# A change to a kernel

A Trainium2 kernel in Tile. Each change is traced through the code before it is run; then its result is given, and at the end why.

## The inputs

From the reference program:

~~~python
D_MODEL = 1024
BATCH = 1
SEQ = 512
DEPTH = 2
CHUNK = 64
D_MIX = D_MODEL
D_ATTN = D_MIX // 2
D_RG = D_MIX // 4
D_S5 = D_MIX - D_ATTN - D_RG
ATTN_HEAD_DIM = 64
ATTN_HEADS = D_ATTN // ATTN_HEAD_DIM
N_PREV_CHUNKS = 8
BAND = (N_PREV_CHUNKS + 1) * CHUNK
REL_CLIP = 128
RG_CONV_WIDTH = 4
RG_BLOCKS = 4
RG_BLOCK_DIM = D_RG // RG_BLOCKS
RG_C = 8.0
S5_GROUP_DIM = 16
S5_GROUPS = D_S5 // S5_GROUP_DIM
S5_STATE = 64
D_IN = 3 * D_ATTN + 2 * D_RG + D_S5
FFN_DIM = 2816
N_EXPERTS = 8
TOP_K = 2
EXPERT_DIM = 2816
EXPERT_BLOCK = 128
N_DENSE = (DEPTH + 1) // 2
N_MOE = DEPTH // 2
EPS = 1e-6
kernel_name = "hybrid_chunk_attn_rglru_s5_moe"
_first_inputs = setup_inputs
_narrow_inputs = setup_inputs
~~~

The reference program's inputs, by name, type and shape:

~~~text
x: float32 [1, 512, 1024]
norm_mix_g: float32 [2, 1024]
w_in: float32 [2, 1024, 2304]
attn_rel_bias: float32 [2, 8, 257]
rg_conv_w: float32 [2, 4, 256]
rg_conv_b: float32 [2, 256]
rg_wx: float32 [2, 4, 64, 64]
rg_bx: float32 [2, 256]
rg_wa: float32 [2, 4, 64, 64]
rg_ba: float32 [2, 256]
rg_lambda: float32 [2, 256]
s5_a_re: float32 [2, 16, 64]
s5_a_im: float32 [2, 16, 64]
s5_log_dt: float32 [2, 16]
s5_b_re: float32 [2, 16, 64, 16]
s5_b_im: float32 [2, 16, 64, 16]
s5_c_re: float32 [2, 16, 16, 64]
s5_c_im: float32 [2, 16, 16, 64]
s5_d: float32 [2, 256]
s5_w_glu: float32 [2, 256, 256]
g_group: float32 [2, 1024]
w_out: float32 [2, 1024, 1024]
norm_ffn_g: float32 [2, 1024]
ffn_w1: float32 [1, 1024, 2816]
ffn_w3: float32 [1, 1024, 2816]
ffn_w2: float32 [1, 2816, 1024]
moe_router: float32 [1, 1024, 8]
moe_w1: float32 [1, 8, 1024, 2816]
moe_w3: float32 [1, 8, 1024, 2816]
moe_w2: float32 [1, 8, 2816, 1024]
final_norm_g: float32 [1024]
~~~

## The kernel

This version passes the check below. Parts that the changes do not touch are left out, as marked.

~~~python
import math
from contextlib import ExitStack
import numpy as np
import concourse.bass as bass
import concourse.tile as tile
from concourse import mybir
from concourse.bass import ds
from concourse._compat import with_exitstack
F32 = mybir.dt.float32
F16 = mybir.dt.float16
I32 = mybir.dt.int32
U32 = mybir.dt.uint32
AF = mybir.ActivationFunctionType
OP = mybir.AluOpType
SP = mybir.EngineType.SP
S = 512
D = 1024
NB = S // 128
KD = D // 128
H = 8
FF = 2816
NF = FF // 128
NE = 8
NG = 16
WS = 1024.0
AS = 16.0
GS = 4.0
QS = 0.25
VS = 16.0
PS = 1024.0
OS = VS * PS
OUT_S = 1.0 / (WS * AS)
EPS = 1e-6
PAIRS = [(0, 7), (1, 6), (2, 5), (3, 4)]
VARS = [[(248, 64), (288, 56), (330, 72)],
# ... lines 36 to 38 left out
NV = 3
NP_ = len(PAIRS)
TOP = [max(n[i] for n in VARS[p]) for i in range(2) for p in range(NP_)]
CAPS = TOP[:4] + TOP[:3:-1]
LOW = [min(n[i] for n in VARS[p]) for i in range(2) for p in range(NP_)]
KEPT = [q for q in range(NE) if q % NP_ < NP_ - 1]
BASE = [sum(TOP[i] for i in KEPT if i < q) for q in range(NE)]
OVB = sum(TOP[q] for q in KEPT)
NI = 336
# ... lines 48 to 61 left out
AHEAD = 4
HI_AHEAD = 6
RAW_BUFS = 8
GEN_BUFS = 5
FETCH0 = 4
WH_BUFS = 8
WL_BUFS = 6
T4_BUFS = 24
T2_BUFS = 12
MAXOV = _max_overflow_blocks()
ZROW = OVB + 128 * MAXOV
ROWS = ZROW + 128
ORDER = [(
# ... lines 75 to 87 left out
UNIT = {"pu.": 4, "px.": 6, "pg.": 8, "q.": 10, "k.": 11}
# ... lines 89 to 91 left out
def tile_trunk(ctx: ExitStack, tc: tile.TileContext, a: dict, out: bass.AP, dbg=None, upto=99):
    nc = tc.nc
    dbg = dbg or {}
    V, A, P, T, SY = nc.vector, nc.scalar, nc.gpsimd, nc.tensor, nc.sync
    cpool = ctx.enter_context(tc.tile_pool(name="cpool", bufs=1))
    smp = ctx.enter_context(tc.tile_pool(name="smp", bufs=4))
    early = ctx.enter_context(ExitStack())
    t4p = early.enter_context(tc.tile_pool(name="t4p", bufs=T4_BUFS))
    t2p = early.enter_context(tc.tile_pool(name="t2p", bufs=T2_BUFS))
    psp = ctx.enter_context(tc.tile_pool(name="psp", bufs=8, space=bass.MemoryType.PSUM))
    drp = ctx.enter_context(tc.tile_pool(name="drp", bufs=1, space=bass.MemoryType.DRAM))
    ctx.enter_context(tc.manual_schedule())
    def t4(shape, dt=F32, name="t"):
        return t4p.tile(shape, dt, tag="t4", name=name)
    def t2(shape, dt=F32, name="s"):
        return t2p.tile(shape, dt, tag="t2", name=name)
    def bank(shape=None, name="ps"):
        return psp.tile(shape or [128, 512], F32, tag="b", name=name)
    def sm(cols, dt=F32, name="sm", bufs=4, tag=None):
        return smp.tile([128, cols], dt, tag=tag or f"sm{name}{cols}", name=name, bufs=bufs)
    def dump(name, ap):
        if name in dbg:
            P.dma_start(dbg[name], ap)
    xt = [cpool.tile([128, D], F32, name=f"x{b}") for b in range(NB)]
    cst = cpool.tile([128, a["cst"].shape[1]], F32, name="cst")
# ... lines 117 to 123 left out
    s5p = cpool.tile([128, 3, 16], F32, name="s5p")
    rgp = cpool.tile([128, 2, 2, 8], F32, name="rgp")
    gcol = cpool.tile([128, 2, 2, 2], F32, name="gcol")
    pcn = cpool.tile([128, 3, 16], F32, name="pcn")
# ... lines 128 to 130 left out
    def load_gain(key, ap, q=A):
        gb[key] = t4([128, D], name=f"g{key}")
        q.dma_start(gb[key], bass.AP(tensor=ap.tensor, offset=ap.offset, ap=[[0, 128], [1, D]]))
# ... lines 134 to 138 left out
    def late_loads():
        A.dma_start(rgp, a["rgp"])
        A.dma_start(gcol, a["gcol"])
        A.dma_start(cst[:, 128:], a["cst"][:, 128:])
    units = []
    raws = [cpool.tile([128, 1024], F32, name=f"raw{i}") for i in range(RAW_BUFS)]
    whs = [cpool.tile([128, 1024], F16, name=f"wh{i}") for i in range(WH_BUFS)]
    wls = [cpool.tile([128, 1024], F16, name=f"wl{i}") for i in range(WL_BUFS)]
    W = Ctx()
    W.n_dma = W.n_hi = W.n_lo = W.pos = W.base = 0
    def w_add(src, n, to=None):
        for o in range(0, n, 1024):
            units.append((src, o, min(1024, n - o), to))
    def w_pump(most=1 << 30):
        while W.n_dma < min(most, len(units)) and W.n_dma - W.n_lo < RAW_BUFS:
            src, o, n, _ = units[W.n_dma]
            SY.dma_start(w_raw(W.n_dma), src(o, n) if callable(src) else src[:, o:o + n])
            W.n_dma += 1
    def w_raw(u):
        return raws[u % RAW_BUFS][:, :units[u][2]]
    def w_hi():
        u = W.n_hi
        if units[u][3] is None:
            A.activation(whs[u % WH_BUFS][:, :units[u][2]], w_raw(u), AF.Copy, scale=WS)
        W.n_hi += 1
# ... lines 164 to 173 left out
        V.scalar_tensor_tensor(lo, w_raw(u), WS, h, op0=OP.mult, op1=OP.subtract)
        W.n_lo += 1
        w_pump()
    def w_ahead(n, nh=0):
        def ok(u, last):
            return u < min(last, len(units)) and units[u][3] is None and u < W.n_dma
        while ok(W.n_lo, min(W.pos + n, W.base + WL_BUFS)):
            w_lo()
        while ok(W.n_hi, min(W.pos + nh, W.base + WH_BUFS)):
            w_hi()
    def w_take(n=1, ahead=AHEAD, hi=HI_AHEAD):
        W.base = W.pos
        w_ahead(n - 1 + ahead, n - 1 + hi)
        r = range(W.pos, W.pos + n)
        assert W.n_lo >= W.pos + n
        W.pos += n
        return [(whs[u % WH_BUFS], wls[u % WL_BUFS]) for u in r]
    def w_get():
        return w_take()[0]
    def w_to(dst):
        assert W.n_lo == W.pos and units[W.n_lo][3] is not None
        w_lo(dst)
        W.pos += 1
        W.base = W.pos
# ... lines 198 to 214 left out
    w_pump()
    def rsqrt_col(ss, n, inv, tagn):
        v = sm(n, name="rv")
        P.tensor_scalar(v, ss, inv, EPS, op0=OP.mult, op1=OP.add)
        y = sm(n, name=f"rw{tagn}")
        P.tensor_tensor(y, v, pcn[:, 0, 0:n], op=OP.pow)
        return y
    def mul(o, x, y, e=None):
        (e or V).tensor_tensor(o, x, y, op=OP.mult)
    def add(o, x, y, e=None):
        (e or V).tensor_tensor(o, x, y, op=OP.add)
    def sub(o, x, y, e=None):
        (e or V).tensor_tensor(o, x, y, op=OP.subtract)
    tcount = [0]
    def tv(n, dt=F32):
        tcount[0] += 1
        return smp.tile([128, n], dt, tag=f"tv{n}_{dt}", name=f"tv{tcount[0]}", bufs=18)
    RND = 12582912.0
    def fma(o, x, c, y, n):
        t = tv(n)
        P.tensor_scalar(t, x, c, None, op0=OP.mult)
        add(o, t, y, P)
    def horner(x, coef, last, n):
        y = tv(n)
        P.tensor_scalar(y, x, coef[0], coef[1], op0=OP.mult, op1=OP.add)
        for c in coef[2:]:
            mul(y, y, x, P)
            P.tensor_scalar(y, y, c, None, op0=OP.add)
        if last is not None:
            mul(y, y, last, P)
        return y
    def vexp(o, x, n):
        P.tensor_tensor(o, pcn[:, 1, 0:n], x, op=OP.pow)
    def vrcp(o, x, n):
        P.tensor_tensor(o, x, pcn[:, 2, 0:n], op=OP.pow)
    def vround(k):
        P.tensor_scalar(k, k, RND, None, op0=OP.add)
        P.tensor_scalar(k, k, RND, None, op0=OP.subtract)
# ... lines 253 to 293 left out
    NP = 16
    are, aim, ldt = s5p[:, 0], s5p[:, 1], s5p[:, 2]
    pc = cpool.tile([128, 16, NP], F32, name="pc")
    dt_, ex, sn, cs, a_re, a_im, f_re, f_im, r8, c8, s8 = (pc[:, i] for i in range(11))
    sp4 = cpool.tile([128, 2, 2, 2], F32, name="sp4")
    rgh = cpool.tile([128, 2, 2, 2], F32, name="rgh")
    sp_xr, sp_yi = tv(NP), tv(NP)
    def small_params():
        vexp(dt_, ldt, NP)
        mul(sp_xr, are, dt_, P)
        mul(sp_yi, aim, dt_, P)
# ... lines 305 to 341 left out
        P.tensor_scalar(z, lv, 0.0, None, op0=OP.max)
        P.tensor_scalar(ng, lv, 0.0, None, op0=OP.min)
# ... lines 344 to 346 left out
        P.tensor_scalar(d2, z, 2.0, None, op0=OP.add)
# ... lines 348 to 351 left out
        P.tensor_scalar(lv, lv, 0.0, None, op0=OP.max)
# ... lines 353 to 357 left out
    def cmul(o_re, o_im, x_re, x_im, y_re, y_im, tmp, e):
        t1, t2 = tmp
        mul(t1, x_re, y_re, e)
        mul(t2, x_im, y_im, e)
        sub(o_re, t1, t2, e)
        mul(t1, x_re, y_im, e)
        mul(t2, x_im, y_re, e)
        add(o_im, t1, t2, e)
    def s5_prep(l):
        Z = Ctx()
# ... lines 368 to 393 left out
        def a1(e=V):
            Z.wb = [t4([128, 8, 8, 16], name=f"wb{i}") for i in range(2)]
            tm = [t4([128, 8, 8, 16], name=f"wbt{i}") for i in range(2)]
            cmul(Z.wb[0], Z.wb[1], big(Z.bb[:, 0]), big(Z.bb[:, 1]), pwb(0, 0), pwb(1, 0), tm, e)
        def a2(e=P):
            Z.ca = [t4([128, 8, 8, 16], name=f"ca{i}") for i in range(2)]
            t1, t2_ = [t4([128, 8, 8, 16], name=f"cat{i}") for i in range(2)]
            cr, ci = Z.bc[:, :, 2], Z.nci
            mul(t1, big(cr), pwb(0, 1), e)
            mul(t2_, big(ci), pwb(1, 1), e)
            add(Z.ca[0], t1, t2_, e)
            mul(t1, big(ci), pwb(0, 1), e)
            mul(t2_, big(cr), pwb(1, 1), e)
            sub(Z.ca[1], t1, t2_, e)
        def a3(e=P):
# ... lines 409 to 411 left out
            E = Z.E
# ... lines 413 to 432 left out
        def a4():
            Z.wbT = [t4([128, 8, 128], name=f"wbT{i}") for i in range(2)]
            for i in range(2):
                for h in range(2):
                    ps = bank([128, 4, 128])
                    for q in range(4):
                        T.transpose(ps[:, q], Z.wb[i][:, 4 * h + q].rearrange("p s c -> p (s c)"), ident)
                    A.activation(Z.wbT[i][:, 4 * h:4 * h + 4], ps, AF.Copy)
            Z.wb = None
# ... lines 442 to 460 left out
        def a6():
            Z.wt = [t4([128, 8, 128], name=f"wt{i}") for i in range(2)]
            for i in range(2):
                P.memset(Z.wt[i], 0.0)
        def a7():
            for i in range(2):
                for k in range(8):
                    A.dma_start(Z.wt[i][16 * k:16 * k + 16, :, 16 * (7 - k):128],
                                Z.K[i][:, :, 0:k + 1].rearrange("p g l c -> p g (l c)"))
            Z.K = None
        Z.steps = [a0, a1, a2, a3, a4, a5, a6, a7]
        return Z
    def mm3(ps, wh, wl, xh, xl, start, stop):
        T.matmul(ps, wh, xh, start=start, stop=False)
        T.matmul(ps, wh, xl, start=False, stop=False)
        T.matmul(ps, wl, xh, start=False, stop=stop)
    def mm3t(ps, xh, xl, wh, wl, start, stop):
        T.matmul(ps, xh, wh, start=start, stop=False)
        T.matmul(ps, xh, wl, start=False, stop=False)
        T.matmul(ps, xl, wh, start=False, stop=stop)
    def split_ps(h, lo, ps, scale):
        A.activation(h, ps, AF.Copy, scale=scale)
        V.scalar_tensor_tensor(lo, ps, scale, h, op0=OP.mult, op1=OP.subtract)
    def norm1(b, g):
        ss = sm(1, name="ss")
        u = t4([128, D], name="u")
        A.activation(u, xt[b], AF.Square, accum_out=ss)
        r = rsqrt_col(ss, 1, 1.0 / D, "n")
        V.scalar_tensor_tensor(u, xt[b], r, g, op0=OP.mult, op1=OP.mult)
        return u
    def norm2(b, u, uh, ul):
        for hf in range(2):
            ps = bank([128, 4, 128])
            for q in range(4):
                T.transpose(ps[:, q], u[:, (4 * hf + q) * 128:(4 * hf + q + 1) * 128], ident)
            split_ps(uh[hf][:, :, b * 128:(b + 1) * 128], ul[hf][:, :, b * 128:(b + 1) * 128], ps, AS)
    def alloc_u(name):
        return [t4([128, 4, 512], F16, name=f"{name}{i}") for i in range(2)]
    def mixer(l, Z, side, n1, n2, u0, n3=lambda b: None):
        st = Ctx()
        uh, ul = alloc_u("uh"), alloc_u("ul")
        us_d = drp.tile([256, 8, 64], F32, name=f"usd{l}")
        ys_d = drp.tile([256, 8, 64], F32, name=f"ysd{l}")
        def load_small():
            st.rgw = t2([128, 2, 2, 128], name="rgw")
            A.dma_start(st.rgw, a["rgw"][l])
            st.wg = t2([128, 2, 256], name="wg")
            A.dma_start(st.wg, a["wglu"][l])
            st.ga = t2([128, 512], name="ga_")
            g = a["g_group"][l]
            A.dma_start(st.ga, bass.AP(tensor=g.tensor, offset=g.offset, ap=[[0, 128], [1, 512]]))
        def proj_v(b, ws, c0, ps):
            m = slice(b * 128, b * 128 + 128)
            for c, (wh, wl) in enumerate(ws, c0):
                for k in range(KD):
                    w = slice(k * 128, k * 128 + 128)
                    mm3t(ps[:, c * 128:(c + 1) * 128], uh[k // 4][:, k % 4, m], ul[k // 4][:, k % 4, m], wh[:, w], wl[:, w],
                         k == 0, k == KD - 1)
            if c0:
                o = st.v[b // 2][:, b % 2]
                split_ps(o[:, :, 0], o[:, :, 1], ps.rearrange("p (h d) -> p h d", h=H), OUT_S * VS)
        def proj(out=None, scale=OUT_S, rr=None, fn=AF.Copy):
            wh, wl = w_get()
            ps = bank()
            for k in range(KD):
                w = slice(k * 128, k * 128 + 128)
                mm3(ps, wh[:, w], wl[:, w], uh[k // 4][:, k % 4], ul[k // 4][:, k % 4], k == 0, k == KD - 1)
            if out is None:
                return ps
            A.activation(out, rr(ps) if rr else ps, fn, scale=scale)
        def rg_conv(i):
            if i == 0:
                st.xc = t4([128, 2, 512], name="xc")
            w = rgp[:, l, i]
            o = st.xc[:, i]
            x0 = st.xr[:, i]
            V.tensor_scalar(o, x0, w[:, 3:4], w[:, 4:5], op0=OP.mult, op1=OP.add)
            for k in (2, 1, 0):
                d = 3 - k
                V.scalar_tensor_tensor(o[:, d:512], x0[:, 0:512 - d], w[:, k:k + 1], o[:, d:512], op0=OP.mult, op1=OP.add)
            if i:
                st.xr = None
        def rg_gates(gi):
            t = t4([128, 2, 512], name="tg")
            if gi:
                st.ta = t
            else:
                st.tx = t
            for i in range(2):
                ps = bank()
                T.matmul(ps, st.rgw[:, gi, i], st.xc[:, i], start=True, stop=True)
                A.activation(t[:, i], ps, AF.Tanh, scale=0.5, bias=rgh[:, l, i, gi:gi + 1])
        def rg_a():
            st.a = t4([128, 2, 512], name="ga")
            for i in range(2):
                A.activation(st.a[:, i], st.ta[:, i], AF.Exp, scale=sp4[:, l, i, 1:2], bias=sp4[:, l, i, 1:2])
            for i in range(2):
                A.activation(st.ta[:, i], st.ta[:, i], AF.Tanh, scale=sp4[:, l, i, 0:1], bias=sp4[:, l, i, 0:1])
            V.scalar_tensor_tensor(st.tx, st.tx, 1.0, st.xc, op0=OP.add, op1=OP.mult)
            mul(st.xc, st.a, st.a, P)
        def rg_b():
            V.scalar_tensor_tensor(st.ta, st.xc, 1.0, st.ta, op0=OP.add, op1=OP.mult)
            A.activation(st.ta, st.ta, AF.Sqrt)
        def rg_scan():
            V.scalar_tensor_tensor(st.tx, st.tx, 0.5, st.ta, op0=OP.mult, op1=OP.mult)
            for i in range(2):
                V.tensor_tensor_scan(st.xc[:, i], st.a[:, i], st.tx[:, i], 0.0, op0=OP.mult, op1=OP.add)
            mul(st.gate, st.xc, st.gate, P)
            st.tx = st.a = st.ta = st.xc = None
        def fnorm(y, gi, k0, half):
            F = Ctx()
            def f1():
                F.sq = t4([128, 2, 512], name="sq")
                A.activation(F.sq, y(), AF.Square)
            def f2():
                ps = bank([128, 512])
                for b in range(NB):
                    for i in range(2):
                        T.matmul(ps[:, b:b + 1], F.sq[:, i, b * 128:(b + 1) * 128], ones[:, 0:1], start=(i == 0), stop=(i == 1))
                ss = sm(4, name="fss")
                V.tensor_copy(ss, ps[:, 0:4])
                r = rsqrt_col(ss, 4, half * half / 256.0, "f")
                F.r2 = sm(4, name="fr2")
                V.tensor_scalar(F.r2, r, half * AS, None, op0=OP.mult)
            def f3():
                if k0 == 0:
                    st.mh[1] = t4([128, 4, 512], F16, name="mh1")
                    st.ml[1] = t4([128, 4, 512], F16, name="ml1")
                pr = bank([128, 512])
                for b in range(NB):
                    T.matmul(pr[:, b * 128:(b + 1) * 128], F.r2[:, b:b + 1].to_broadcast([128, 128]), ident, start=True, stop=True)
                for i in range(2):
                    V.scalar_tensor_tensor(F.sq[:, i], y()[:, i], gcol[:, l, gi, i:i + 1], pr, op0=OP.mult, op1=OP.mult)
                A.activation(st.mh[1][:, k0:k0 + 2], F.sq, AF.Copy)
                sub(st.ml[1][:, k0:k0 + 2], F.sq, st.mh[1][:, k0:k0 + 2])
            return f1, f2, f3
        def s5_out():
            A.dma_start(us_d.rearrange("(h p) s c -> p h s c", h=2), st.us)
        def s5_in():
            st.U = t4([128, NG, 64], name="U")
            src = us_d.rearrange("(g ch) s c -> s ch g c", ch=16)
            for k in range(8):
                A.dma_start(st.U[16 * k:16 * k + 16], src[7 - k])
        def s5_state():
            hb = []
            for i in range(2):
                ps = bank([128, 8, 64])
                for g in range(NG):
                    r = slice(64 * (g % 2), 64 * (g % 2) + 64)
                    T.matmul(ps[r, g // 2], Z.wbT[i][:, g // 2, r], st.U[:, g], start=True, stop=True)
                hb.append(ps)
# ... lines 612 to 620 left out
        def s5_scan():
            rr = Z.R.rearrange("p j c -> p (j c)")
            tm = st.dm
            for i in range(2):
                V.tensor_tensor_scan(tm[i][:, 1].rearrange("p j c -> p (j c)"), rr,
                                     tm[i][:, 0].rearrange("p j c -> p (j c)"), 0.0, op0=OP.mult, op1=OP.add)
            st.sp = t4([128, 2, 8, 64], name="s5p_")
            P.memset(st.sp[:, :, :, 0:1], 0.0)
            er, ei = Z.E[:, 0, :, 0:63], Z.E[:, 1, :, 0:63]
            sr, si = tm[0][:, 1, :, 0:63], tm[1][:, 1, :, 0:63]
            cmul(st.sp[:, 0, :, 1:64], st.sp[:, 1, :, 1:64], sr, si, er, ei, (tm[0][:, 0, :, 0:63], tm[1][:, 0, :, 0:63]), P)
            st.dm = None
        def s5_y(par):
# ... lines 634 to 636 left out
            if True:
                ps = bank([128, 8, 64])
                r = slice(64 * par, 64 * par + 64)
                for jj in range(8):
                    T.matmul(ps[:, jj], Z.wt[par][:, jj], st.U[:, 2 * jj + par], start=True, stop=False)
# ... lines 642 to 647 left out
        def s5_back1():
            dst = ys_d.rearrange("(g ch) s c -> s ch g c", ch=16)
            for s in range(8):
                A.dma_start(dst[s], st.ys[16 * s:16 * s + 16])
        def s5_back2():
            st.yT = t4([128, 2, 512], name="yT")
            A.dma_start(st.yT, ys_d.rearrange("(h p) s c -> p h (s c)", h=2))
        def s5_glu(i):
            if i == 0:
                st.y2 = t4([128, 2, 512], name="y2")
            if True:
# ... lines 659 to 661 left out
                tg = t2([128, 512], name="tg")
                A.activation(tg, ps, AF.Tanh, scale=0.5)
                yv = st.y2[:, i].rearrange("p (c s) -> p s c", s=8)
                V.scalar_tensor_tensor(yv, tg.rearrange("p (s c) -> p s c", s=8), 1.0,
# ... lines 666 to 669 left out
        def load_bias(hp):
            t = t4([128, 2, 512], name="bias")
            A.dma_start(t, a["bias"][l, hp])
            bias[hp] = t
        def att_s(u):
# ... lines 675 to 680 left out
            for s in range(2):
                r = slice(64 * s, 64 * s + 64)
                ps = bank()
                m = slice(qb * 128, qb * 128 + 128)
                T.matmul(ps[:, :n], st.q[hp][:, s, m], st.kh[hp][:, s, 0:n], start=True, stop=False)
                T.matmul(ps[:, :n], st.q[hp][r, s, m], st.kl[hp // 2][r, hp % 2, 0:n], start=False, stop=True)
                V.tensor_tensor_reduce(sc[:, s, :n], ps[:, :n], bias[hp][:, s, 512 - n:512], 1.0, -3.0e38,
                                       op0=OP.add, op1=OP.max, accum_out=mx[:, s:s + 1])
            if qb == NB - 1:
                del st.q[hp], st.kh[hp]
# ... lines 691 to 693 left out
            for s in range(2):
                A.activation(sc[:, s, :n], sc[:, s, :n], AF.Exp, bias=nm[:, s:s + 1], accum_out=sl[:, s:s + 1])
            AT[u] = (sc, sl)
        def att_t(u):
            hp, qb = divmod(u, 4)
            n = 128 * (qb + 1)
            sc, sl = AT[u]
            pT = (t2 if qb < 2 else t4)([128, 2, 2, 256 if qb < 2 else 512], F16, name="pT")
            for s in range(2):
                ps = bank()
                for kb in range(qb + 1):
                    T.transpose(ps[:, kb * 128:(kb + 1) * 128], sc[:, s, kb * 128:(kb + 1) * 128], ident)
                split_ps(pT[:, s, 0, :n], pT[:, s, 1, :n], ps[:, :n], PS)
            V.reciprocal(sl, sl)
            AT[u] = (pT, sl)
        def att_pv(u):
# ... lines 710 to 714 left out
            for s in range(2):
                for kb in range(qb + 1):
                    m = slice(kb * 128, kb * 128 + 128)
                    v = st.v[kb // 2][:, kb % 2, 2 * hp + s]
                    T.matmul(po[:, s], pT[:, s, 0, m], v, start=(kb == 0), stop=False)
# ... lines 720 to 724 left out
        def att_o1(qb):
            ss = sm(1, name="ss")
            o = t2([128, 512], name="o")
            A.activation(o, osb[qb], AF.Square, accum_out=ss)
            r = rsqrt_col(ss, 1, 1.0 / (512 * OS * OS), "n")
            V.scalar_tensor_tensor(o, osb[qb], r, st.ga, op0=OP.mult, op1=OP.mult)
            osb[qb] = o
        def att_o2(qb):
            if qb == 0:
                st.mh[0] = t4([128, 4, 512], F16, name="mh0")
                st.ml[0] = t4([128, 4, 512], F16, name="ml0")
            ps = bank([128, 4, 128])
            o = osb.pop(qb)
            for q in range(4):
                T.transpose(ps[:, q], o[:, q * 128:(q + 1) * 128], ident)
            split_ps(st.mh[0][:, :, qb * 128:(qb + 1) * 128], st.ml[0][:, :, qb * 128:(qb + 1) * 128], ps, AS / OS)
        wo = []
        def load_wo():
            t = t4([128, 2, D], F16, name="wo")
            w_to((t[:, 0], t[:, 1]))
            wo.append(t)
        wops = {}
        def w_out(b, hf, part=None):
            c = slice(hf * 512, hf * 512 + 512)
            m = slice(b * 128, b * 128 + 128)
            if part != 1:
                wops[b, hf] = bank()
            for k in range(KD) if part is None else range(4 * part, 4 * part + 4):
                i = 1 - k // 4
                mm3t(wops[b, hf], st.mh[i][:, k % 4, m], st.ml[i][:, k % 4, m], wo[k][:, 0, c], wo[k][:, 1, c],
                     k == 0, k == KD - 1)
            if part != 0:
                V.scalar_tensor_tensor(xt[b][:, c], wops.pop((b, hf)), OUT_S, xt[b][:, c], op0=OP.mult, op1=OP.add)
        def run(key):
            for f in side.pop(key, []):
                f()
        st.v = [t4([128, 2, H, 2, 64], F16, name=f"v{i}") for i in range(2)]
        g = gb["mix", l]
        u = u0
        for b in (0, 1):
            if b not in u:
                u[b] = norm1(b, g)
        run("start")
# ... lines 768 to 772 left out
        for b in range(NB):
# ... lines 774 to 776 left out
            proj_v(b, ws, 0, pv[b])
            if b < 2 and b + 2 not in u:
                u[b + 2] = norm1(b + 2, g)
            run(("v", b))
# ... lines 781 to 788 left out
        st.q, st.kh, st.kl = {}, {}, {}
        def pu(i):
            if i == 0:
                st.us = t4([128, 2, 8, 64], name="us")
            proj(st.us[:, i].rearrange("p s c -> p c s"), rr=lambda ps: ps.rearrange("p (c s) -> p c s", s=8))
        def px(i):
            if i == 0:
                st.xr = t4([128, 2, 512], name="xr")
            proj(st.xr[:, i])
        def pg(i):
            if i == 0:
                st.gate = t4([128, 2, 512], name="gate")
            proj(st.gate[:, i], fn=AF.Gelu_apprx_tanh)
        def qk(i, isk):
            ps = proj()
            half = (slice(0, 64), slice(64, 128))
            sc = OUT_S * QS if isk else OUT_S * 0.125 / QS
            if isk:
                h = st.kh[i] = t2([128, 2, 512], F16, name="kh")
                if i % 2 == 0:
                    st.kl[i // 2] = t2([128, 2, 512], F16, name="kl")
                lo = st.kl[i // 2][:, i % 2]
                for s in range(2):
                    A.activation(h[half[s], s], ps[half[s]], AF.Copy, scale=sc)
                for s in range(2):
                    V.scalar_tensor_tensor(lo[half[s]], ps[half[s]], sc, h[half[s], s], op0=OP.mult, op1=OP.subtract)
                for s in range(2):
                    V.tensor_copy(h[half[1 - s], s], h[half[s], s])
            else:
                h = st.q[i] = t2([128, 2, 512], F16, name="q")
                for s in range(2):
                    A.activation(h[half[s], s], ps[half[s]], AF.Copy, scale=sc)
                for s in range(2):
                    V.scalar_tensor_tensor(h[half[1 - s], s], ps[half[s]], sc, h[half[s], s], op0=OP.mult, op1=OP.subtract)
        st.mh, st.ml = [None, None], [None, None]
# ... lines 824 to 827 left out
        def un1(b):
            u[b] = n1(b)
        acts = dict(pu=pu, px=px, pg=pg, so=s5_out, si=s5_in, c=rg_conv, z=rg_gates, ra=rg_a, S=att_s, T=att_t, V=att_pv, q=q, k=k, b=load_bias, rb=rg_b, rs=rg_scan, s1=s5_state, s2=s5_scan, s3=s5_y,
                    s4=s5_back1, s5=s5_back2, g=s5_glu, f1=f1, f2=f2, f3=f3, e1=e1, e2=e2, e3=e3, wo=load_wo, o=att_o1, t=att_o2,
                    W=w_out, n=un1, N=lambda b: n2(b, u.pop(b)), r=n3, x=lambda i: side[i](), wa=lambda: w_ahead(AHEAD, HI_AHEAD))
# ... lines 833 to 837 left out
    def make_norm(key, l, tok=None):
        def n1(b):
            u = norm1(b, gb[key, l])
            if tok is not None:
                t = raws[4 + b].bitcast(F16).rearrange("p (i d) -> p i d", i=2)
                tok.append(t)
                A.activation(t[:, 0], u, AF.Copy, scale=AS)
                V.scalar_tensor_tensor(t[:, 1], u, AS, t[:, 0], op0=OP.mult, op1=OP.subtract)
            return u
        def n2(b, u):
            if b == 0:
                hh["h"], hh["l"] = alloc_u("fh"), alloc_u("fl")
            norm2(b, u, hh["h"], hh["l"])
# ... lines 851 to 858 left out
    for b in range(NB):
        dump(f"xm0_{b}", xt[b])
    if upto < 1:
        return
    y_d = drp.tile([ROWS, D], F32, name="y_d")
# ... lines 864 to 871 left out
    def ffn_dense():
        gh, gl = [], []
        def evac(f, pp):
            if f % 4 == 0:
                gh.append(t4([128, 4, 512], F16, name="gh"))
                gl.append(t4([128, 4, 512], F16, name="gl"))
            sl = t2([128, 512], name="slu")
            A.activation(sl, pp[0], AF.Silu, scale=OUT_S)
            V.scalar_tensor_tensor(sl, pp[1], OUT_S * GS, sl, op0=OP.mult, op1=OP.mult)
            A.activation(gh[-1][:, f % 4], sl, AF.Copy)
            sub(gl[-1][:, f % 4], sl, gh[-1][:, f % 4])
        def half(ps, ws, c):
            wh, wl = ws
            for k in range(KD):
                w = slice(k * 128, k * 128 + 128)
                mm3(ps[:, c], wh[:, w], wl[:, w], hh["h"][k // 4][:, k % 4, c], hh["l"][k // 4][:, k % 4, c], k == 0, k == KD - 1)
        lo, hi, al = slice(0, 256), slice(256, 512), slice(0, 512)
        for f in range(NF):
            pp = [bank(), bank()]
            if f == 0:
                ws = w_take(2)
                for m in range(2):
                    half(pp[m], ws[m], lo)
                n2(2, u.pop(2))
                n2(3, u.pop(3))
                for m in range(2):
                    half(pp[m], ws[m], hi)
            else:
                for m in range(2):
# ... lines 901 to 905 left out
        sc = 1.0 / (GS * WS)
        for dt in range(KD):
            ws = w_take(3)
            cd = slice(dt * 128, dt * 128 + 128)
            for b in range(NB):
                ps = bank([128, 128])
                m = slice(b * 128, b * 128 + 128)
                for f in range(NF):
                    wh, wl = ws[f // 8]
                    c = slice((f % 8) * 128, (f % 8) * 128 + 128)
                    mm3t(ps, gh[f // 4][:, f % 4, m], gl[f // 4][:, f % 4, m], wh[:, c], wl[:, c], f == 0, f == NF - 1)
                V.scalar_tensor_tensor(xt[b][:, cd], ps, sc, xt[b][:, cd], op0=OP.mult, op1=OP.add)
                if dt == KD - 1:
                    u1[b] = norm1(b, gb["mix", 1])
            if dt == 4:
                load_gain(("mix", 1), a["norm_mix_g"][1])
    ffn_dense()
    for b in range(NB):
        dump(f"xf0_{b}", xt[b])
    if upto < 2:
        return
    def ctile(name, shape, dt=F32):
        return cpool.tile([128] + shape, dt, name=name)
    rt = ctile("rt", [KD, NE])
    P.dma_start(rt, a["router"])
    rth = ctile("rth", [2, KD, NE], F16)
    A.activation(rth[:, 0], rt, AF.Copy, scale=WS)
    V.scalar_tensor_tensor(rth[:, 1], rt, WS, rth[:, 0], op0=OP.mult, op1=OP.subtract)
    tri16 = ctile("tri16", [3, 128], F16)
# ... lines 935 to 944 left out
    def route(b):
        ps = bank([128, NE])
        m = slice(b * 128, b * 128 + 128)
        for k in range(KD):
            mm3t(ps, hh["h"][k // 4][:, k % 4, m], hh["l"][k // 4][:, k % 4, m], rth[:, 0, k], rth[:, 1, k], k == 0, k == KD - 1)
        V.max(mx[:, b], ps)
        V.max_index(ix[:, b], mx[:, b], ps)
        V.tensor_copy(ixf[:, b], ix[:, b, 0:2])
        V.tensor_tensor(oh[:, b], i8.unsqueeze(1).to_broadcast([128, 2, NE]), ixf[:, b].unsqueeze(2).to_broadcast([128, 2, NE]), op=OP.is_equal)
        add(m16[:, b], oh[:, b, 0], oh[:, b, 1])
# ... lines 955 to 963 left out
    for b in range(NB):
        dump(f"xm1_{b}", xt[b])
    if upto < 3:
        return
    hh["h"] = hh["l"] = None
    sub(gt[:, 2], mx[:, :, 1], mx[:, :, 0], P)
    A.activation(gt[:, 2], gt[:, 2], AF.Exp, scale=OUT_S)
    P.tensor_scalar(gt[:, 0], gt[:, 2], 1.0, None, op0=OP.add)
    P.tensor_tensor(gt[:, 0], gt[:, 0], pcn[:, 2, 0:NB], op=OP.pow)
# ... lines 973 to 984 left out
    mp = ctx.enter_context(tc.tile_pool(name="mp", bufs=1))
    genp = ctx.enter_context(tc.tile_pool(name="genp", bufs=GEN_BUFS))
    def mtile(name, shape, dt=F32):
        return mp.tile([128] + shape, dt, name=name)
    def gen(shape, dt=F32, name="gen"):
        return genp.tile([128] + shape, dt, tag="gen", name=name)
# ... lines 991 to 995 left out
    def ld13(r, f):
        w_add(lambda o, n: a["mw13"][ds(es[r], 1), f, :, o:o + n].rearrange("a p c -> p (a c)"), 2048)
    def ld2(r, c):
        w_add(lambda o, n: a["mw2"][ds(es[r], 1), c, :, o:o + n].rearrange("a p c -> p (a c)"), FF)
# ... lines 1000 to 1002 left out
    for pair in PAIRS:
        for f in range(NF):
            for r in pair:
                ld13(r, f)
        for c in range(KD):
            for r in pair:
                ld2(r, c)
    w_pump()
    cs, er = mtile("cs", [8]), mtile("er", [8])
    def arrange(dst, src):
        V.tensor_copy(dst[:, 0:4], src[:, 0:4])
        for i in range(4):
            V.tensor_copy(dst[:, 4 + i:5 + i], src[:, 7 - i:8 - i])
    arrange(er, cix)
    eq = mtile("eq", [8, NE])
    V.tensor_tensor(eq, er.unsqueeze(2).to_broadcast([128, 8, NE]), i8.unsqueeze(1).to_broadcast([128, 8, NE]), op=OP.is_equal)
    posm = mtile("posm", [NB, NE])
    V.scalar_tensor_tensor(posm, psr, 1.0, m16, op0=OP.add, op1=OP.mult)
    tp = mtile("tp", [NB, 8, NE])
    posq = mtile("posq", [NB, 8])
    V.tensor_tensor(tp, posm.unsqueeze(2).to_broadcast([128, NB, 8, NE]), eq.unsqueeze(1).to_broadcast([128, NB, 8, NE]), op=OP.mult)
    V.tensor_reduce(posq, tp, axis=mybir.AxisListType.X, op=OP.add)
    xgs = [mtile(f"xg{i}", [16 * max(TOP[p] + TOP[4 + p] for p in range(i, NP_, 2))], F16) for i in range(2)]
    gbuf = mtile("gbuf", [2 * NF * max(TOP[p] + TOP[4 + p] for p in range(NP_))], F16)
    ohb = mtile("ohb", [NB * max(TOP[p] + TOP[4 + p] for p in range(NP_))], F16)
    def carve(buf, off, k, n):
        return buf[:, off:off + k * n].rearrange("p (k n) -> p k n", k=k)
    def place(p, i):
        return TOP[p] if i else 0
    class Expert:
        def __init__(self, N, xg, g):
            self.N, self.xg, self.g = N, xg, g
            self.two = N > 256
            self.nblk = next(k for k in range(1, 9) if N % k == 0 and N // k <= 128)
            self.rows = N // self.nblk
        def banks(self):
            if self.two:
                return [bank()[:, :self.N] for _ in range(2)]
            t = bank([128, 2, 256])
            return [t[:, i, :self.N] for i in range(2)]
        def gather(self, d, oh_, low=V.tensor_copy):
            ps = self.banks()
            for i in range(2):
                for b in range(NB):
                    T.matmul(ps[i], tok[b][:, i, d * 128:(d + 1) * 128], oh_[:, b], start=(b == 0), stop=(b == NB - 1))
            A.activation(self.xg[0][:, d], ps[0], AF.Copy)
            low(self.xg[1][:, d], ps[1])
        def up(self, f, get):
            N = self.N
            ps = self.banks()
            for m in range(2):
                wh, wl = get()
                for k in range(KD):
                    w = slice(k * 128, k * 128 + 128)
                    mm3(ps[m], wh[:, w], wl[:, w], self.xg[0][:, k], self.xg[1][:, k], k == 0, k == KD - 1)
            sg = sgp()
            gh, gl = self.g
            A.activation(sg[:, 0, :N], ps[0], AF.Silu, scale=OUT_S)
            V.scalar_tensor_tensor(sg[:, 1, :N], ps[1], OUT_S * GS, sg[:, 0, :N], op0=OP.mult, op1=OP.mult)
            A.activation(gh[:, f], sg[:, 1, :N], AF.Copy)
            sub(gl[:, f], sg[:, 1, :N], gh[:, f], P)
        def down(self, dt, get):
            N = self.N
            ps = bank()
            for f in range(NF):
                if f % 8 == 0:
                    wh, wl = get()
                c = slice((f % 8) * 128, (f % 8) * 128 + 128)
                gh, gl = self.g
                mm3(ps[:, :N], wh[:, c], wl[:, c], gh[:, f], gl[:, f], f == 0, f == NF - 1)
            self.yt = ytp()
            A.activation(self.yt[:, :N], ps[:, :N], AF.Copy, scale=1.0 / (GS * WS))
        def turn(self):
            ps = bank([128, 4, 128])
            for i in range(self.nblk):
                T.transpose(ps[:self.rows, i], self.yt[:, i * self.rows:(i + 1) * self.rows], ident)
            return ps[:self.rows, :self.nblk]
        def back(self, dt, dst):
            ps = self.turn()
            c = slice((dt % 2) * 128, (dt % 2) * 128 + 128)
            if dt % 2 == 0:
                self.y = gen([self.nblk, 256], name="y")
            V.tensor_copy(self.y[:self.rows, :, c], ps)
            if dt % 2:
                P.dma_start(dst(slice((dt // 2) * 256, (dt // 2) * 256 + 256)).rearrange("(i r) d -> r i d", r=self.rows), self.y[:self.rows])
    def sgp():
        return mp.tile([128, 2, max(TOP)], F32, tag="sg", name="sg", bufs=3)
    def ytp():
        return mp.tile([128, max(TOP)], F32, tag="yt", name="yt", bufs=2)
    def ohv(p, i):
        n = TOP[i * NP_ + p]
        return carve(ohb, NB * place(p, i), NB, n)
    def xgv(p, i, n):
        t = TOP[i * NP_ + p]
        o = 16 * place(p, i)
        return [carve(xgs[p % 2], o + 8 * t * j, 8, t)[:, :, :n] for j in range(2)]
    def onehot(p, i, b):
        q = i * NP_ + p
        V.tensor_scalar(ohv(p, i)[:, b], iota1[:, :TOP[q]], posq[:, b, q:q + 1], None, op0=OP.is_equal)
    def gathers(p, d, low=V.tensor_copy):
        for i in range(2):
            n = TOP[i * NP_ + p]
            Expert(n, xgv(p, i, n), None).gather(d, ohv(p, i), low)
# ... lines 1106 to 1113 left out
    V.tensor_tensor(fit, bq(cs, NV), caps_c, op=OP.is_le)
# ... lines 1115 to 1129 left out
    V.tensor_tensor(te, cbk.unsqueeze(3).to_broadcast([128, 3, 8, NE]), eq.unsqueeze(1).to_broadcast([128, 3, 8, NE]), op=OP.mult)
# ... lines 1131 to 1134 left out
    V.tensor_scalar(nb, ov, 0.0, None, op0=OP.is_gt)
# ... lines 1136 to 1139 left out
    w_ahead(2, 2)
    for d in range(4, KD):
        if d == KD - 1:
            _, ctls = nc.values_load_multi_w_load_instructions(ctl[0:1, 0:5], min_val=0, max_val=max(NV, MAXOV))
        gathers(0, d, A.copy if d < 6 else V.tensor_copy)
# ... lines 1145 to 1150 left out
    slot = mtile("slot", [NB, 2])
# ... lines 1152 to 1155 left out
        V.tensor_scalar(dl, ost, 128.0, float(OVB), op0=OP.mult, op1=OP.add)
        sub(dl, dl, ecap)
        add(so, pos, bq(dl, NB))
        V.tensor_tensor(sl, pos, bq(ecap, NB), op=OP.is_ge)
# ... lines 1160 to 1166 left out
        V.tensor_reduce(slot, ts, axis=mybir.AxisListType.X, op=OP.add)
        V.tensor_copy(sloti, slot)
    def blocks():
        ib = iota[:, 0:MAXOV].unsqueeze(2).to_broadcast([128, MAXOV, NE])
        V.tensor_tensor(ob[:, 0], ib, bq(ost, MAXOV), op=OP.is_ge)
        V.tensor_tensor(ob[:, 1], ib, bq(cum, MAXOV), op=OP.is_lt)
        mul(ob[:, 0], ob[:, 0], ob[:, 1])
        mul(ob[:, 0], ob[:, 0], bq(i8, MAXOV))
        V.tensor_reduce(obf, ob[:, 0], axis=mybir.AxisListType.X, op=OP.add)
        V.tensor_copy(obe, obf)
    ctr = mtile("ctr", [1])
    V.memset(ctr, float(OVB))
    def beyond(it):
# ... lines 1180 to 1182 left out
        rel = mp.tile([128, NB, 2], F32, name="rel")
        V.tensor_scalar(rel, slot, ctr, None, op0=OP.subtract)
        x = Expert(128, [carve(xgs[1], 1024 * i, 8, 128) for i in range(2)], [carve(gbuf, 128 * NF * i, NF, 128) for i in range(2)])
        o2 = gen([2, NB, 128], F16, name="o2")
        for b in range(NB):
            V.tensor_scalar(o2[:, 0, b], iota[:, :128], rel[:, b, 0:1], None, op0=OP.is_equal)
            V.scalar_tensor_tensor(o2[:, 1, b], iota[:, :128], rel[:, b, 1:2], o2[:, 0, b], op0=OP.is_equal, op1=OP.add)
        for d in range(KD):
            x.gather(d, o2[:, 1])
        o2 = None
        jobs = [(a["mw13"], f, o, 1024) for f in range(NF) for o in (0, 1024)]
        jobs += [(a["mw2"], c, o, n) for c in range(KD) for o, n in ((0, 1024), (1024, 1024), (2048, 768))]
        ahead = []
        def get():
            while jobs and len(ahead) < 2:
                src, c, o, n = jobs.pop(0)
                r = gen([1024], name="rawo")
                SY.dma_start(r[:, :n], src[ds(e, 1), c, :, o:o + n].rearrange("a p c -> p (a c)"))
                ahead.append((r, n))
            r, n = ahead.pop(0)
            t = gen([2, 1024], F16, name="hlo")
            A.activation(t[:, 0, :n], r[:, :n], AF.Copy, scale=WS)
            V.scalar_tensor_tensor(t[:, 1, :n], r[:, :n], WS, t[:, 0, :n], op0=OP.mult, op1=OP.subtract)
            return t[:, 0], t[:, 1]
        for f in range(NF):
            x.up(f, get)
        for dt in range(KD):
            x.down(dt, get)
            x.back(dt, lambda c: y_d[ds(it * 128 + OVB, 128), c])
        V.tensor_scalar(ctr, ctr, 128.0, None, op0=OP.add)
# ... lines 1213 to 1215 left out
    def pair_last(p, ex):
        YS = 16.0
        load = gen([D], name="gfin")
        g = a["final_norm_g"]
        A.dma_start(load, bass.AP(tensor=g.tensor, offset=g.offset, ap=[[0, 128], [1, D]]))
        oT = mp.tile([128, 2, 2, S], F16, name="oT", tag="oT")
        ge = mp.tile([128, 2, NB], F32, name="ge", tag="ge")
        ssq = mp.tile([128, 2, NB], F32, name="ssq", tag="ssq")
        def setup():
            for i in range(2):
                o = ohv(p, i)
                for j in range(2):
                    ps = bank()
                    for b in range(NB):
                        T.matmul(ps[:ex[i].rows, b * 128:(b + 1) * 128], o[:, b, j * ex[i].rows:(j + 1) * ex[i].rows],
                                 tri16[:, 2], start=True, stop=True)
                    V.tensor_copy(oT[:ex[i].rows, i, j], ps[:ex[i].rows])
        def gates():
            tg = mp.tile([128, NB, 2, NE], F32, name="tg", tag="tg")
            te = mp.tile([128, NB, NE], F32, name="tge", tag="tge")
            for k in range(2):
                mul(tg[:, :, k], oh[:, :, k], gt[:, k].unsqueeze(2).to_broadcast([128, NB, NE]))
            add(te, tg[:, :, 0], tg[:, :, 1])
            for i in range(2):
                mul(tg[:, :, i], te, eq[:, i * NP_ + p].unsqueeze(1).to_broadcast([128, NB, NE]))
                V.tensor_reduce(ge[:, i], tg[:, :, i], axis=mybir.AxisListType.X, op=OP.add)
            V.tensor_scalar(ge, ge, 1.0 / YS, None, op0=OP.mult)
        yg = {}
        def fetch(b, k):
            yg[b, k] = gen([D], name="yg")
            P.indirect_dma_start(out=yg[b, k], out_offset=None, in_=y_d[:, :],
                                 in_offset=bass.IndirectOffsetOnAxis(ap=sloti[:, b, k:k + 1], axis=0))
        def scale(b, k):
            A.activation(yg[b, k], yg[b, k], AF.Copy, scale=gt[:, k, b:b + 1])
        def merge(b, k):
            add(xt[b], yg.pop((b, k)), xt[b], P)
        st = Ctx()
        def back(i, dt):
            ps = ex[i].turn()
            r = ex[i].rows
            if dt % 2 == 0 and i == 0:
                st.yh = gen([2, 2, 2, 256], F16, name="yh")
            c = slice((dt % 2) * 128, (dt % 2) * 128 + 128)
            A.activation(st.yh[:r, i, 0, :, c], ps, AF.Copy, scale=YS)
            V.scalar_tensor_tensor(st.yh[:r, i, 1, :, c], ps, YS, st.yh[:r, i, 0, :, c], op0=OP.mult, op1=OP.subtract)
        def combine(c0, n, b, yh):
            ps = bank([128, 2, 256])
            m = slice(b * 128, b * 128 + 128)
            c = slice(c0 % 256, c0 % 256 + n)
            for i in range(2):
                r = ex[i].rows
                for t, (h, j) in enumerate(((0, 0), (0, 1), (1, 0), (1, 1))):
                    T.matmul(ps[:, i, :n], oT[:r, i, j, m], yh[:r, i, h, j, c], start=(t == 0), stop=(t == 3))
            c = slice(c0, c0 + n)
            for i in range(2):
                V.scalar_tensor_tensor(xt[b][:, c], ps[:, i, :n], ge[:, i, b:b + 1], xt[b][:, c], op0=OP.mult, op1=OP.add)
        steps = {1: [setup], 2: [gates]}
        keys = [(b, k) for b in range(NB) for k in range(2)]
        dsteps = {}
        for n, key in enumerate(keys):
            dsteps.setdefault(FETCH0 + n, []).append(lambda key=key: fetch(*key))
            dsteps.setdefault(FETCH0 + 2 + n, []).append(lambda key=key: scale(*key))
            dsteps.setdefault(FETCH0 + 2 + n, []).append(lambda key=key: merge(*key))
        for f in range(NF):
            for x in ex:
                x.up(f, w_get)
            for fn in steps.pop(f, []):
                fn()
        last = None
        todo = []
        for dt in range(KD):
            for i, x in enumerate(ex):
                x.down(dt, w_get)
                if last is not None:
                    back(*last)
                    if last[0] and last[1] == KD - 2:
                        todo = [(last[1] * 128, 128, b, st.yh) for b in range(NB)]
                    elif last[0] and last[1] % 2:
                        todo = [(last[1] * 128 - 128, 256, b, st.yh) for b in range(NB)]
                last = (i, dt)
                for _ in range(2 if dt < KD - 1 else 4):
                    if todo:
                        combine(*todo.pop(0))
                for fn in dsteps.pop(2 * dt + i, []):
                    fn()
        back(*last)
        n0 = D - 128
        lo, hi = slice(0, n0), slice(n0, D)
        of = [gen([D], name="of") for b in range(NB)]
        for b in range(NB):
            A.activation(of[b][:, lo], xt[b][:, lo], AF.Square, accum_out=ssq[:, 0, b:b + 1])
            mul(of[b][:, lo], xt[b][:, lo], load[:, lo], P)
        for b in range(NB):
            combine(n0, 128, b, st.yh)
            A.activation(of[b][:, hi], xt[b][:, hi], AF.Square, accum_out=ssq[:, 1, b:b + 1])
            add(ssq[:, 0, b:b + 1], ssq[:, 0, b:b + 1], ssq[:, 1, b:b + 1])
            r = rsqrt_col(ssq[:, 0, b:b + 1], 1, 1.0 / D, "n")
            V.scalar_tensor_tensor(of[b][:, hi], xt[b][:, hi], r, load[:, hi], op0=OP.mult, op1=OP.mult)
            A.activation(of[b][:, lo], of[b][:, lo], AF.Copy, scale=r)
            SY.dma_start(out[b * 128:(b + 1) * 128], of[b])
    def pair(p, v):
        late = {3: slots} if p == 0 else {}
        n = VARS[p][v]
        ex = []
        off = 0
        for i in range(2):
            g = [carve(gbuf, off + NF * n[i] * j, NF, n[i]) for j in range(2)]
            off += 2 * NF * n[i]
            ex.append(Expert(n[i], xgv(p, i, n[i]), g))
        if p == NP_ - 1:
            return pair_last(p, ex)
        for f in range(NF):
            for x in ex:
                x.up(f, w_get)
            if NF - 11 < f < NF - 2:
                onehot(p + 1, *divmod(f - NF + 10, NB))
            if f in late:
                late[f]()
        last = None
        def back(i, dt):
            o, m = BASE[i * NP_ + p], n[i]
            ex[i].back(dt, lambda c: y_d[o:o + m, c])
        for dt in range(KD):
            for i, x in enumerate(ex):
                x.down(dt, w_get)
                if last is not None:
                    back(*last)
                last = (i, dt)
            gathers(p + 1, dt)
        back(*last)
    def choose(p, v):
        if v == len(VARS[p]) - 1:
            pair(p, v)
            return dict(W.__dict__)
        start = dict(W.__dict__)
        with tc.If(ctls[p] < v + 1) as c:
            pair(p, v)
        end = dict(W.__dict__)
        W.__dict__.update(start)
        with c.Else():
            other = choose(p, v + 1)
        assert end == other
        return end
    for p in range(NP_):
        choose(p, 0)
def _skew_index():
    i = np.arange(128)[:, None]
    j = np.arange(512)[None, :]
    return np.clip(i + 384 - j, -128, 128) + 128
def pack(inputs):
# ... lines 1366 to 1374 left out
    def w13(w1, w3):
        n = w1.shape[0]
        t = np.stack([w1.reshape(n, 8, 128, NF, 128), w3.reshape(n, 8, 128, NF, 128)], axis=1)
        return c(t.transpose(0, 4, 3, 1, 2, 5)).reshape(n, NF, 128, 2048)
    def w2(w_):
        n = w_.shape[0]
        return c(w_.reshape(n, NF, 128, 8, 128).transpose(0, 3, 2, 1, 4)).reshape(n, 8, 128, FF)
# ... lines 1382 to 1395 left out
    for i, k in enumerate(("rg_wx", "rg_wa")):
        for b in range(4):
            r = slice(64 * (b % 2), 64 * (b % 2) + 64)
            g[:, r, i, b // 2, r] = f[k][:, b]
    o["rgw"] = g
# ... lines 1401 to 1423 left out
def kernel(**inputs):
    import concourse.bacc as _bacc
    from concourse.bass_utils import run_bass_kernel_spmd as _run
    arrays = pack(inputs)
    nc = _bacc.Bacc("TRN2", target_bir_lowering=False, num_devices=1)
    aps = {k: nc.dram_tensor(k, v.shape, mybir.dt.from_np(v.dtype), kind="ExternalInput").ap() for k, v in arrays.items()}
    out = nc.dram_tensor("out", (S, D), F32, kind="ExternalOutput").ap()
    with tile.TileContext(nc) as tc:
        tile_trunk(tc, aps, out)
    r = _run(nc, [arrays], core_ids=[0])
    return r.results[0]["out"].reshape(1, S, D)
~~~

## The check

Each version is built for the chip and then run in the instruction-level simulator with its race detector on. The run must end, and the outputs must be finite and agree with the reference within bounds. A version can fail by a data race, a semaphore race, a deadlock, NaN or inf, wrong values, a read of memory that it has not written, or a refusal by the build. The simulator fills memory that was never written with NaN and refuses most reads of bytes that still belong to an earlier tile. Tile gives a tile its slot at its first write; tiles of one tag take their slots in the order in which the code first writes them, while other ready work may be reordered; a deadlock over slots is found when the kernel is built. The race detector takes semaphore waits and drains, with what follows from them, as order. Queue order serves between TensorE's matmuls and transposes, except in the row-tile case below; on another engine it does not order a compute instruction's write after an earlier compute instruction's read, whatever the distance. It also counts as data races, when nothing orders them, two engines on one PSUM bank and 32-partition quadrant, reads included; two matmuls from different row tiles of one tiling mode into one bank and quadrant; and two Pool instructions in which different Q7 cores both read or both write the same 16 partitions, the cores being counted from each operand's start partition. A wait on an engine's compute instruction covers its earlier compute instructions. Most reads of SBUF or PSUM bytes last written under another tensor's name are refused, padding included.

## Change 1, to the kernel above

~~~diff
--- before.py
+++ after.py
@@ -1283,6 +1283,8 @@
                 fn()
         last = None
         todo = []
+        n0 = D - 256
+        of = []
         for dt in range(KD):
             for i, x in enumerate(ex):
                 x.down(dt, w_get)
@@ -1298,21 +1300,26 @@
                         combine(*todo.pop(0))
                 for fn in dsteps.pop(2 * dt + i, []):
                     fn()
+                if dt >= KD - 2 and not todo and not of:
+                    of = [gen([D], name="of") for b in range(NB)]
+                    sq = gen([n0], name="sq")
+                    for b in range(NB):
+                        mul(of[b][:, :n0], xt[b][:, :n0], load[:, :n0], P)
+                    for b in range(NB):
+                        A.activation(sq, xt[b][:, :n0], AF.Square, accum_out=ssq[:, 0, b:b + 1])
         back(*last)
-        n0 = D - 128
-        lo, hi = slice(0, n0), slice(n0, D)
-        of = [gen([D], name="of") for b in range(NB)]
         for b in range(NB):
-            A.activation(of[b][:, lo], xt[b][:, lo], AF.Square, accum_out=ssq[:, 0, b:b + 1])
-            mul(of[b][:, lo], xt[b][:, lo], load[:, lo], P)
-        for b in range(NB):
-            combine(n0, 128, b, st.yh)
-            A.activation(of[b][:, hi], xt[b][:, hi], AF.Square, accum_out=ssq[:, 1, b:b + 1])
-            add(ssq[:, 0, b:b + 1], ssq[:, 0, b:b + 1], ssq[:, 1, b:b + 1])
-            r = rsqrt_col(ssq[:, 0, b:b + 1], 1, 1.0 / D, "n")
-            V.scalar_tensor_tensor(of[b][:, hi], xt[b][:, hi], r, load[:, hi], op0=OP.mult, op1=OP.mult)
-            A.activation(of[b][:, lo], of[b][:, lo], AF.Copy, scale=r)
-            SY.dma_start(out[b * 128:(b + 1) * 128], of[b])
+            combine(D - 128, 128, b, st.yh)
+            A.activation(sq[:, :D - n0], xt[b][:, n0:], AF.Square, accum_out=ssq[:, 1, b:b + 1])
+        for h in range(2):
+            c = slice(2 * h, 2 * h + 2)
+            add(ssq[:, 0, c], ssq[:, 0, c], ssq[:, 1, c])
+            r = rsqrt_col(ssq[:, 0, c], 2, 1.0 / D, "n")
+            for i in range(2):
+                b = 2 * h + i
+                V.scalar_tensor_tensor(of[b][:, n0:], xt[b][:, n0:], r[:, i:i + 1], load[:, n0:], op0=OP.mult, op1=OP.mult)
+                A.activation(of[b][:, :n0], of[b][:, :n0], AF.Copy, scale=r[:, i:i + 1])
+                SY.dma_start(out[b * 128:(b + 1) * 128], of[b])
     def pair(p, v):
         late = {3: slots} if p == 0 else {}
         n = VARS[p][v]
~~~

### Trace

**Step 1. The diff by hunk.**
- Hunk 1 moves `n0` before the `dt` loop, changes it from `D - 128` = 896 to `D - 256` = 768, and sets `of = []`.
- Hunk 2, inside the loop: under `if dt >= KD - 2 and not todo and not of`, it takes four `of` tiles and one `sq` tile of tag "gen". It writes `of[b][:, :n0]` on Pool, and `sq` plus `ssq[:, 0, b]` on ScalarE.
- Hunk 3, the tail: `combine(D - 128, 128, b, st.yh)` for each b, a 256-column square into `sq`, then two halves with a two-column `rsqrt_col`, a VectorE product, a ScalarE scale and the out DMA. The old full-width allocation and per-block loop go.

**Step 2. When does the new block fire?**
`todo` is filled after `back(*last)` when `last[0]` is 1 and `last[1]` is odd or 6.
- dt=6, i=0: last = (1,5), so todo = four entries (512, 256, b, yh). Two are popped and two remain. The block does not fire.
- dt=6, i=1: last = (0,6). `back(0,6)` runs, the two remaining entries are popped, and todo is empty. The `dsteps` entry for 13 runs, then the block fires.
- dt=7, i=0: last = (1,6), so todo = four entries (768, 128). `of` is not empty, so the block never fires again.

It fires exactly once, at dt=6, i=1.

**Step 3. Are columns 0..767 of `xt` final there?**
Combines with c0 = 0, 256, 512, each 256 wide, come from last = (1,1), (1,3), (1,5), and all are issued by then. The merges sit at `FETCH0 + 2 + n`, with n up to 7, so 4+2+7 = 13 = 2*6+1. The last runs in the same trip, before the block, and the others in earlier trips. Later combines write only 768..895 and 896..1023. The values are complete, and the `xt` dependencies are tracked by Tile.

**Step 4. Does the tail arithmetic cover every column once?**
`sq[:, :D - n0]` is 256 columns and squares `xt[b][:, 768:]` after both 128-wide combines. `ssq[:, 0, c] + ssq[:, 1, c]` gives the full sum for two blocks. `r[:, i:i + 1]` belongs to b = 2h+i. `of[:, :768]` is x·g scaled by r, and `of[:, 768:]` is x·r·g. The numbers would match the old ones.
The todo at dt=7, i=0 has four entries and four pops (`2 if dt < KD - 1 else 4`), so it is drained.

**Step 5. Operands.**
`rsqrt_col(ssq[:, 0, c], 2, ...)` uses `pcn[:, 0, 0:2]` and new small tiles of two columns from `smp`. These are [128,2] SBUF operands on Pool, which is legal. The new tags add little space, and the SBUF total cannot be formed from the printed lines.

**Step 6. How many "gen" slots are live when the block runs?**
`genp = ... tile_pool(name="genp", bufs=GEN_BUFS)` with `GEN_BUFS = 5`, and `gen` always uses `tag="gen"`. All these tiles share five slots. The live ones after dt=6, i=1:
- `load` ("gfin"): still read by `load[:, n0:]` in the last VectorE products.
- `st.yh`: the new one taken in `back(0,6)` (dt % 2 == 0 and i == 0). It is still to be written by `back(1,6)`, `back(0,7)`, `back(1,7)` and read by the combines of 768 and 896.
- `of[0]`, `of[1]`, `of[2]`, `of[3]`: live until their out DMAs.
- `sq`: live until the tail squares.

The older `yh` and the `yg` tiles end with the combines and merges already issued. The sum is 1+1+4+1 = 7 against 5.

**Step 7. Did the old code also exceed five, and why did it go through?**
Old tail: `load`, `yh`, four `of` = 6. `of[3]` had to take the slot of `yh`. The last reads of `yh` are TensorE matmuls in `combine(n0, 128, b, st.yh)`. Those need four PSUM banks out of eight and nothing from `of[3]`. All writes of `yh` had been issued before. So `yh` was released while ScalarE stood at `of[3]`, and an excess of one was harmless. The new code needs its own examination.

**Step 8. First wait in the new code: `of[3]`.**
Slots hold `load`, `yh`, `of[0]`, `of[1]`, `of[2]`. `mul(of[3]...)` on Pool must wait for `yh` to be released. That needs the dt=7 work: `down` with its ScalarE `yt` copy, `back` with ScalarE writes of `yh`, and then the combines. Pool itself has nothing there which these need: the printed `down`, `turn`, `back` and `combine` use TensorE, ScalarE and VectorE. So Pool's wait by itself is not fatal.

**Step 9. Second wait: `sq`.**
Its first write is `A.activation(sq, xt[0][:, :n0], ..., accum_out=ssq[:, 0, 0:1])`, after `of[3]` in the tag's order. In ScalarE's code order this stands before the `yt` copy of (6→7) work and before `back(1,6)`. If ScalarE keeps that order, `yh` is never finished or released, so `of[3]` never gets its slot and `sq` never follows.

**Step 10. Could reordering ready ScalarE work rescue it?**
Suppose the dt=7 work and all combines go ahead of the `sq` activation. Then `yh` is released and `of[3]` takes its slot. The five slots hold `load`, `of[0]`..`of[3]`. `sq` needs one of these:
- `load` ends with `V.scalar_tensor_tensor(of[b][:, n0:], ..., r[:, i:i + 1], load[:, n0:], ...)` for b=3. This needs `r`, which needs `ssq[:, 0]` and `ssq[:, 1]`, both written by activations whose output is `sq`.
- Each `of[b]` ends with `SY.dma_start(out..., of[b])`, after writes that also need `r`.

Every holder therefore waits on `sq`, and `sq` waits on a holder. The cycle is closed on every schedule.

**Step 11. Remaining places.**
Each combine takes one bank from `psp`'s eight, and no row or column range changes. `ssq` columns are all written before the add. Omitted lines in `slots` and `beyond` do not enlarge the pool: its `bufs` is in print.

**Step 12. Weighing.**
The values would be right and the new reads are covered. The slot demand is not: seven live "gen" tiles for five slots, of which six (`load`, four `of`, `sq`) must be live together whatever the order. The forecast is a slot deadlock, found at build.

Verdict before the run: it deadlocks (chance of passing: 3 in 100).

### Result

The version deadlocked.

~~~text
DeadlockException: Deadlock detected!
Tile of_53309 (needed by I-53314, InstTensorTensor from kernel.py::223) is waiting for a slot of tag 'gen' of pool 'genp' (bufs=5); all of that tag's slots are held by gfin_49291, of_53306, of_53307, of_53308, yh_53279.
If the tiles on a line above must be live at the same time, raise bufs= for their tag or give some of them another tag.
  line 1438, in kernel: with tile.TileContext(nc) as tc:
~~~

## Trying a fix

Step 6 found it, with steps 8 to 10 closing the cycle: `of_53309` is `of[3]`, I-53314 its Pool `mul`, and the five holders are `load` (`gfin_49291`), `yh_53279` and three earlier `of` tiles. A repair must finish rows without `of` slots; `xt` can hold them in place.

~~~diff
--- before.py
+++ after.py
@@ -1302,10 +1302,9 @@
                     fn()
                 if dt >= KD - 2 and not todo and not of:
-                    of = [gen([D], name="of") for b in range(NB)]
+                    of = xt
                     sq = gen([n0], name="sq")
                     for b in range(NB):
+                        A.activation(sq, xt[b][:, :n0], AF.Square, accum_out=ssq[:, 0, b:b + 1])
                         mul(of[b][:, :n0], xt[b][:, :n0], load[:, :n0], P)
-                    for b in range(NB):
-                        A.activation(sq, xt[b][:, :n0], AF.Square, accum_out=ssq[:, 0, b:b + 1])
         back(*last)
         for b in range(NB):
~~~

Only `load`, the current `yh` and `sq` remain live in "gen", three of five, and no `sq` slot depends on later code. Working in place requires each square before its product, hence the swapped order; later combines write columns 768 and up, disjoint from the scaled ones, and the tail squares precede their products. The remaining risk is SBUF space for the two-column `rsqrt_col` tags, which the deadlock may have hidden; it is small. Chance of passing: 89 in 100.

The patched version passed the check.

The patched version passed, so the slot cycle is gone in the simulator's build and run; it was not run on a chip. It cures the fault and keeps the early, split norm. It gives up the separate `of` copies and each block's Pool product running ahead of its square. "A repair must finish rows without `of` slots" is too strong: the old tail passed with four. The swapped loop order was not tested alone.

## Why change 1 failed

The check's statement gives the rule: a tag's tiles get their slots in the order of their first writes, so a waiting tile needs some holder to end without it. The old tail was protected because every write of `yh` preceded `of[3]`, and the last readers of `yh` were TensorE matmuls that needed nothing from `of[3]`.

On a chip. The build stops while the instructions are being ordered, so no program exists and nothing reaches a chip.

On a chip. The build stops while the instructions are being ordered, so no program exists and nothing reaches a chip.

The trace in hindsight. The forecast was right. Steps 6 and 9 decided it: the slot count, and the ScalarE squares standing ahead of the remaining `yh` writes. The message confirms the first wait, named in step 8. The build stopped there, so the second cycle of step 10, with `sq` waiting on `load` and the four `of`, was not reached; the count of six in step 12 is right, and the patched version has no such cycle. Step 9 rested on ScalarE keeping code order, which the message fits but does not state. The patched version supports steps 3 and 4, since it keeps the same early and split arithmetic, with the rows held in `xt`. Step 1 speaks of three hunks where the diff has two: the loop block and the tail are both in the second.

To carry over. When work that takes tiles is moved earlier, count every live tile of the shared tag at the new point, including tiles whose later uses now follow the moved work. A count above `bufs` is a deadlock only if every holder's last use depends on the waiting tile or on a tile behind it in the tag's order.
